# A change to a kernel

A Trainium2 kernel in raw Bass. Each change is traced through the code before it is run; then its result is given, and at the end why.

## The inputs

From the reference program:

~~~python
D_MODEL = 1024
BATCH = 1
SEQ = 256
DEPTH = 2
CHUNK = 64
PE_DIM = 256
EPS = 1e-6
M_HEADS = 4
M_DK = 256
M_DV = 256
M_QK = M_HEADS * M_DK
M_V = M_HEADS * M_DV
CONV_K = 4
R_HEADS = 4
R_DK = 256
R_DV = 512
R_QK = R_HEADS * R_DK
R_V = R_HEADS * R_DV
ROPE_BASE = 10000.0
D_FF = 4 * D_MODEL
IN_SIZES = (M_QK, M_QK, M_V, M_V, M_HEADS, M_HEADS, R_QK, R_QK, R_V, R_V, D_MODEL, D_MODEL)
N_IN = M_QK * 2 + M_V * 2 + M_HEADS * 2 + R_QK * 2 + R_V * 2 + D_MODEL * 2
F_GATE_OFFSET = M_QK * 2 + M_V * 2 + M_HEADS
GLA_HEADS = 4
GLA_VW = D_MODEL // 2
GLA_DV = GLA_VW // GLA_HEADS
GLA_KW = GLA_VW // 2
GLA_DK = GLA_KW // GLA_HEADS
GLA_LORA = 16
GLA_TAU = 16.0
GLA_CHUNK = 64
RWKV_W = D_MODEL - GLA_VW
RWKV_HEAD = 64
RWKV_HEADS = RWKV_W // RWKV_HEAD
RWKV_W_LORA = 32
RWKV_A_LORA = 32
RWKV_G_LORA = 96
RWKV_LNX_EPS = 64e-5
ATT_HEADS = 8
ATT_HEAD = D_MODEL // ATT_HEADS
IDX_HEADS = 8
IDX_DIM = 64
TOPK_MAX = 256
Q_BLOCK = 128
ROPE_THETA = 10000.0
NEG = -1e30
def setup_inputs(seed=0):
    out = dict(first_inputs(seed))
    for name, value in second_inputs(seed + 1).items():
        if name != "x":
            out[name + "_2"] = value
    return out
def setup_inputs(seed=0):
    import zlib
    import numpy as np
    out = dict(_drawn_inputs(seed))
    spreads = {}
    factors = {'conv_b': 5.812,
     'norm3_g': 3.933,
     'gla_a_b_2': 4.439,
     'gla_norm_g_2': 4.668,
     'rwkv_w2_2': 8.0,
     'rwkv_a0_2': 3.334,
     'rwkv_lnx_g_2': 2.856,
     'rwkv_lnx_b_2': 5.013}
    for name, (base, spread) in spreads.items():
        noise = np.random.default_rng([zlib.crc32(name.encode()), seed]).standard_normal(out[name].shape)
        drawn = base * np.exp(spread * noise) if base else spread * noise
        out[name] = __import__('jax').numpy.asarray(drawn.astype(out[name].dtype))
    for name, factor in factors.items():
        out[name] = (out[name] * factor).astype(out[name].dtype)
    return out
~~~

## The kernel

This version passes the check below. Parts that the changes do not touch are left out, as marked.

~~~python
from contextlib import ExitStack
import numpy as np
import concourse.bass as bass
from concourse import mybir
F32 = mybir.dt.float32
F32R = mybir.dt.float32r
U32 = mybir.dt.uint32
ALU = mybir.AluOpType
ACT = mybir.ActivationFunctionType
AXX = mybir.AxisListType.X
P = 128
D = 1024
S = 256
TT = S // P
KD = D // P
LAYERS = 2
CW = 512
KB = 4
TW = KB * CW
RAW = 4
SPLIT = 2
EPS = 1e-6
HEADS = 4
MDV = 256
# ... lines 25 to 31 left out
for _name, _n, _per in ORDER_A:
    for _i in range(_n):
        CHUNK[_name, _i] = _c
        TILE[_name, _i] = _t
        _c, _t = _c + 1, _t + _per
# ... lines 37 to 40 left out
TAKEN = []
# ... lines 42 to 62 left out
CONST_A = {}
# ... lines 64 to 69 left out
CHUNK_T = 64
LEVELS = 6
CONST_B = {}
# ... lines 73 to 81 left out
EVEN, EVEN_OUT, ODD, ODD_OUT = 0, 12, 148, 156
PEER_Q, PEER_UV = (16, 160), (20, 164)
TILES_B = 292
ALPHA = (2 * LAYERS) ** 0.25
LN_EPS, LNX_EPS = 1e-5, 64e-5
GH, GDK, GDV = 4, 64, 128
RH, RN = 8, 64
EW = 512
# ... lines 90 to 92 left out
KEYS, PH, PK = 128, 8, 16
JH = KEYS // 2
PAIRS = JH // 2
GT = 4
HOT = 3
GROUPS = S // GT
EXPERT_PAIRS = 2 * PAIRS
# ... lines 100 to 118 left out
PAIRS_BEFORE = {_h: _p + (_u == UNITS - 1) for _p in GROUPS_IN for _u, _h in GROUPS_IN[_p]}
# ... lines 120 to 122 left out
def mid_groups(p):
    return [g for u, g in GROUPS_IN.get(p, ()) if u < UNITS - 1]
def end_groups(p):
    return [g for u, g in GROUPS_IN.get(p, ()) if u == UNITS - 1]
# ... lines 127 to 142 left out
ORDER_B = [("gqk", EVEN, 1, "act"), ("gv", EVEN + 2, 1, "act"), ("gg", EVEN + 4, 1, "act"), ("r", EVEN + 6, 1, "act"),
           ("k", EVEN + 8, 1, "act"), ("v", EVEN + 10, 1, "act"), ("eout", EVEN_OUT, 2, "dve"), ("pq0", PEER_Q[0], 2, "act"),
           ("oqi", ODD, 1, "dve"), ("okv", ODD + 2, 1, "dve"), ("oq", ODD + 4, 2, "dve"), ("oout", ODD_OUT, 2, "dve"),
           ("pq1", PEER_Q[1], 2, "act")]
CHUNK_B, TILE_B, READ_B = {}, {}, []
for _name, _t, _n, _by in ORDER_B:
    for _i in range(_n):
        CHUNK_B[_name, _i] = len(READ_B)
# ... lines 151 to 160 stand in the diff
G2, W2 = (slice(0, 96), slice(0, EW)), (slice(96, 128), slice(0, EW))
GA2, A2 = (slice(0, 32), slice(EW, EW + 256)), (slice(32, 64), slice(EW, 2 * EW))
EROW = {"gla_g": slice(0, GDV), "lnx_g": slice(GDV, GDV + EW), "lnx_b": slice(GDV + EW, GDV + 2 * EW)}
EROWS = GDV + 2 * EW
HALVES = tuple(slice(t * P, (t + 1) * P) for t in range(TT))
FT = EW // P
GP = GH // 2
CH = P // CHUNK_T
# ... lines 169 to 181 stand in the diff
class Order:
    def __init__(self, eng, own):
        self.eng, self.own, self.count = eng, own, {}
    def __call__(self, ins, signal=None):
        s = self.own if signal is None else signal
        self.count[s] = self.count.get(s, 0) + 1
        ins.then_inc(s, 1)
        self.eng.wait_ge(s, self.count[s])
    def also(self, ins):
        self.count[self.own] = self.count.get(self.own, 0) + 1
        ins.then_inc(self.own, 1)
    def settle(self):
        self.eng.wait_ge(self.own, self.count[self.own])
class Common:
    def __init__(self, nc, ctx, weights):
        def sb(name, shape, dt=F32):
            return ctx.enter_context(nc.sbuf_tensor(name, shape, dt))
# ... lines 199 to 201 left out
        self.raw = sb("raw", [P, RAW, TW])
# ... lines 203 to 208 left out
        self.ident = self.ident_sb[:, :]
        self.psum = [ctx.enter_context(nc.psum_tensor(f"bank{b}", [P, CW], F32)) for b in range(8)]
        self.raw_loaded = [sem(f"raw_loaded{r}") for r in range(RAW)]
        self.hi_ready = sem("hi_ready")
# ... lines 213 to 216 left out
def first_block(nc, ctx, m, x_in, rows, cols, bgate, p_t, w_pe, final_row, identity, consts_a):
    raw, w_hi, w_lo, x, act_hi, act_lo, ident, psum = m.raw, m.w_hi, m.w_lo, m.x, m.act_hi, m.act_lo, m.ident, m.psum
    raw_loaded, hi_ready, lo_ready, tile_used, x_ready = m.raw_loaded, m.hi_ready, m.lo_ready, m.tile_used, m.x_ready
    def sb(name, shape, dt=F32, stack=ctx):
        return stack.enter_context(nc.sbuf_tensor(name, shape, dt))
# ... lines 222 to 225 left out
    def cst(name):
        first, n = CONST_A[name]
        return const_a[:, first:first + n]
# ... lines 229 to 259 left out
    stats = sb("stats", [P, TT, HEADS, 2], F32, memory)
# ... lines 261 to 320 left out
    def wait_read(eng, c):
        by_act, count = TAKEN[c]
        eng.wait_ge(read_act if by_act else read_dve, count)
    with nc.Block() as block:
        @block.sync
        def _(sp):
            sp.dma_start(x[:, :, :], x_in).then_inc(x_loaded, 16)
            for r in range(RAW):
                sp.dma_start(raw[:, r, :], m.weights[r]).then_inc(raw_loaded[r], 16)
            with sp.Fori(1, LAYERS * TILES_A // RAW + 1) as n:
                for r in range(RAW):
                    sp.wait_ge(lo_ready, n * RAW + (r - RAW + 1))
                    sp.dma_start(raw[:, r, :], m.weights[n * RAW + r]).then_inc(raw_loaded[r], 16)
        @block.gpsimd
        def _(pool):
            pool.dma_start(ident, identity).then_inc(const_loaded, 16)
# ... lines 337 to 361 left out
        def _(pe):
# ... lines 363 to 366 left out
            def natural(base, k0, c, per, hi, lo, ready, tiles, half):
                for j in range(per) if tiles is None else tiles:
# ... lines 369 to 373 left out
                    for kk, t in [(n, t) for t in range(TT) for n in range(KB)] if apart else [(n, t) for n in range(KB) for t in range(TT)]:
                        ki = j * KB + kk
                        ts = slice(t * P, (t + 1) * P)
# ... lines 377 to 379 left out
                        if apart and t == 0 and kk == KB - 1:
                            last.then_inc(half, 1)
# ... lines 382 to 406 left out
            with pe.Fori(0, LAYERS) as layer:
# ... lines 408 to 411 left out
                def nat(name, i, hi, lo, ready=None, tiles=None, half=None):
# ... lines 413 to 418 left out
                def by_tile(first):
                    return lambda j: pe.wait_ge(t_lo, first + 2 * (j + 1))
# ... lines 421 to 445 left out
                nc.tensor.matmul(psum[7][:, HEADS:2 * HEADS], cst("cum"), lf[:, 1, :], start=False, stop=True).then_inc(gate_mm, 1)
# ... lines 447 to 533 left out
                for half, (one, two) in enumerate((("ffa1", "ffa2"), ("ffb1", "ffb2"))):
                    for i in range(4):
                        feat(one, i, act_hi, act_lo, by_tile(T_H2) if half == 0 and i == 0 else None)
                    for i in range(2):
                        nat(two, i, mix_hi, mix_lo, lambda j: pe.wait_ge(ff_lo, 4 * half + j + 1), half=half_done if half and i else None)
# ... lines 539 to 717 left out
        def _(dve):
            def split_lo(base, k):
                dve.wait_ge(hi_ready, base + (k + 1))
                nc.vector.tensor_tensor(w_lo[:, k % SPLIT, :], raw[:, k % RAW, :], w_hi[:, k % SPLIT, :].bitcast(F32), ALU.subtract).then_inc(lo_ready, 1)
# ... lines 722 to 725 left out
            with dve.Fori(0, LAYERS) as layer:
# ... lines 727 to 738 left out
                def norm(i, name=None):
# ... lines 740 to 751 left out
                    if i == 0:
                        dve.wait_ge(col_loaded, layer * 32 + 32)
                        dve.wait_ge(gw_split, 1)
                        V.tensor_tensor(gw_lo[:, :, :].rearrange("p k n -> p (k n)"), col[:, COL["gatew"]:COL["gatew"] + 64],
                                        gw_hi[:, :, :].rearrange("p k n -> p (k n)").bitcast(F32), ALU.subtract).then_inc(gw_split, 1)
                    g0 = COL[f"norm{i + 1}"]
                    first = (T_H, T_H2, T_H3)[i]
                    for b in range(KD // 2):
                        dve.wait_ge(t_hi, first + b + 1)
# ... lines 761 to 764 left out
                def mixed(first, k0, banks=range(KD // 2)):
                    for b in banks:
                        dve.wait_ge(t_hi, first + b + 1)
# ... lines 768 to 824 left out
                def statistics(src, t, h):
                    do(V.bn_stats(st6[:, :], src))
                    do(V.bn_aggr(stats[:, t, h, :], st6[:, :]), stats_ready if (t, h) == (TT - 1, HEADS - 1) else None)
# ... lines 828 to 834 left out
                def m_output(h):
                    dve.wait_ge(y_done, h + 1)
                    for t in range(TT):
                        total = psum[6 + t][:, MDV:MDV + 1]
# ... lines 839 to 886 left out
                for i in range(2):
# ... lines 888 to 890 left out
                    for t in range(TT):
                        cs = slice(i * CW, (i + 1) * CW)
# ... lines 893 to 949 left out
                for i in range(2):
# ... lines 951 to 955 left out
                    for t in range(TT):
                        cs = slice(i * CW, (i + 1) * CW)
# ... lines 958 to 961 left out
                def add(name, i, t, signal):
                    cs = slice(i * CW, (i + 1) * CW)
# ... lines 964 to 973 left out
                for half, (one, two) in enumerate((("ffa1", "ffa2"), ("ffb1", "ffb2"))):
                    for i in range(4):
# ... lines 976 to 978 left out
                        dve.wait_ge(ff_hi, 4 * half + i + 1)
                        do(V.tensor_tensor(mix_lo[:, 4 * i:4 * i + 4, :], conv[:, :, :], mix_hi[:, 4 * i:4 * i + 4, :].bitcast(F32), ALU.subtract), ff_lo)
                    for i in range(2):
                        stream(two, i, left=1 if half and i else 0)
                        if half:
                            r = row_of(two, i)
                            for t in range(TT):
                                cs = slice(i * CW, (i + 1) * CW)
# ... lines 987 to 991 left out
                for i in range(2):
                    stream("peg", i, left=i)
                    dve.wait_ge(pe_mm, 1)
                    for t in range(TT):
                        dve.wait_ge(gated, 10 + TT * i + t + 1)
                        cs = slice(i * CW, (i + 1) * CW)
# ... lines 998 to 1010 left out
def second_block(nc, ctx, m, base, erows, ecols, lora_w, side_w, keys, ln_rows, consts_b, spill, out):
    raw, w_hi, w_lo, x, act_hi, act_lo, ident, psum = m.raw, m.w_hi, m.w_lo, m.x, m.act_hi, m.act_lo, m.ident, m.psum
    raw_loaded, hi_ready, lo_ready, tile_used = m.raw_loaded, m.hi_ready, m.lo_ready, m.tile_used
    V, A = nc.vector, nc.scalar
    total = base + TILES_B
    def sb(name, shape, dt=F32, stack=ctx):
        return stack.enter_context(nc.sbuf_tensor(name, shape, dt))
# ... lines 1018 to 1020 left out
    def cst(name):
        first, n = CONST_B[name]
        return const_even[:, first:first + n] if first < CONST_EVEN else const_rest[:, first - CONST_EVEN:first - CONST_EVEN + n]
    small = sb("small", [P, 64])
# ... lines 1025 to 1030 left out
    erow = sb("erow", [P, EROWS], F32, even)
    ecol = sb("ecol", [P, ECOLS], F32, even)
    ymix = sb("ymix", [P, TT, D], F32, even)
    gla = ExitStack()
# ... lines 1035 to 1048 left out
    side_hi = sb("side_hi", [P, KD, 2 * P], F32R, side_scope)
    side_lo = sb("side_lo", [P, KD, 2 * P], F32R, side_scope)
    side_scope.close()
    attn = sb("attn", [P, 2, TT, GP, P], F32, gla)
    state = sb("state", [P, CHUNKS, GP, 2 * P], F32, gla)
    qz = sb("qz", [P, CH, GP, S], F32, gla)
# ... lines 1055 to 1060 stand in the diff
    pinc = sb("pinc", [P, FT, S], F32, rw)
    pinv = sb("pinv", [P, FT, S], F32, rw)
    kk = sb("kk", [P, FT, S], F32, rw)
    kp = sb("kp", [P, FT, S], F32, rw)
    kt = sb("kt", [P, FT, S], F32, rw)
    cw = sb("cw", [P, FT, S], F32, rw)
    pm = sb("pm", [P, FT, S], F32, rw)
    bt = sb("bt", [P, FT, S], F32, rw)
    ar = sb("ar", [P, FT, 2, S], F32, rw)
    lrb = sb("lrb", [P, TT, 2, FT, 2, CHUNK_T], F32, rw)
# ... lines 1071 to 1077 stand in the diff
    r6 = sb("r6", [P, RH, 6], F32, rw)
    rw.close()
    even.close()
    def by_half(buf):
        return buf[:, :, :].rearrange("p f s -> p (f s)").rearrange("p (t e f s) -> p t e f s", t=TT, e=2, f=FT)
    def nat_of(buf):
        return buf[:, :, :].rearrange("p f s -> p (f s)").rearrange("p (t n) -> p t n", t=TT)
    sq = sgw
    nat = {"a": nat_of(cw), "b": nat_of(pm), "k": nat_of(pinv), "v": nat_of(sgw)}
    dd, xx = by_half(asig), by_half(kk)
    zz, tat, uu = nat_of(asig), bt, nat_of(kt)
    norm = ymix[:, :, EW:2 * EW]
    fade = [nat_of(buf)[:, t, :].rearrange("p (f s) -> p f s", f=FT) for buf, t in ((kp, 0), (kp, 1), (kk, 0))]
# ... lines 1091 to 1150 left out
    before = {}
# ... lines 1152 to 1155 left out
        before[_k] = holder.get(buffer[_k])
        holder[buffer[_k]] = _k
    def hi_of(k):
        return w_hi3[:, :] if buffer[k] == SPLIT else w_hi[:, buffer[k], :]
    def lo_of(k):
        return w_lo3[:, :] if buffer[k] == SPLIT else w_lo[:, buffer[k], :]
# ... lines 1162 to 1166 left out
    lo_pool = sem("lo_pool")
# ... lines 1168 to 1177 left out
    even_pe, even_act, even_dve = sem("even_pe"), sem("even_act"), sem("even_dve")
    rw_pe, rw_act, rw_dve = sem("rw_pe"), sem("rw_act"), sem("rw_dve")
    rw_out = sem("rw_out")
    chain_pe, chain_dve = sem("chain_pe"), sem("chain_dve")
# ... lines 1182 to 1205 left out
    def wait_lo(eng, k):
        by_pool, count = LO_COUNT[k - base] if k >= base else (False, k + 1)
        eng.wait_ge(lo_pool if by_pool else lo_ready, count)
    block = ctx.enter_context(nc.Block())
    @block.sync
    def _(sp):
        def stream(first, end, source):
            for k in range(first, end):
                wait_lo(sp, k - RAW)
                sp.dma_start(raw[:, k % RAW, :], m.weights[source + k - first]).then_inc(raw_loaded[k % RAW], 16)
        at = base + RAW
        for layer in range(LAYERS):
            first = base + PEER_UV[layer]
# ... lines 1219 to 1239 left out
    def _(pool):
        pool.dma_start(side_raw[:, :, :], side_w).then_inc(side_loaded, 16)
        pool.dma_start(const_even[:, :], consts_b[:, 0:CONST_EVEN]).then_inc(b_const, 16)
        pool.dma_start(const_rest[:, :], consts_b[:, CONST_EVEN:CONSTS_B]).then_inc(b_const, 16)
        pool.dma_start(lora[:, :], lora_w).then_inc(even_loaded, 16)
        pool.dma_start(ecol[:, :], ecols).then_inc(even_loaded, 16)
        pool.dma_start(erow[:, :], erows.partition_broadcast(P)).then_inc(even_loaded, 16)
# ... lines 1247 to 1276 stand in the diff
            ln_load(2 * layer + 1)
        peer_layer(0)
        pool.wait_ge(x_ready, normed(1, TT - 1))
        ln_load(2)
        pool.wait_ge(att_lo, 2)
        pool.dma_start(keys_sb, keys[1]).then_inc(keys_loaded, 16)
        peer_layer(1)
    @block.tensor
    def _(pe):
        mm = nc.tensor.matmul
# ... lines 1287 to 1289 left out
        def natural(name, i, tiles=(0, 1), split=None, half=None):
# ... lines 1291 to 1293 left out
            for j in tiles:
# ... lines 1295 to 1297 left out
                for kk_, t in [(n, t) for t in range(TT) for n in range(KB)] if apart else [(n, t) for n in range(KB) for t in range(TT)]:
# ... lines 1299 to 1306 left out
                    if apart and t == 0 and ki == KD - 1:
                        last.then_inc(half, 1)
# ... lines 1309 to 1347 left out
        last.then_inc(even_pe, 1)
        natural("gv", 0)
        pe.wait_ge(even_loaded, 48)
        pe.wait_ge(even_act, EVEN_ACT["gates"])
# ... lines 1352 to 1354 left out
        last.then_inc(even_pe, 1)
# ... lines 1356 to 1358 left out
        last.then_inc(even_pe, 1)
        natural("gg", 0)
        pe.wait_ge(even_dve, EVEN_DVE["la"])
        pe.wait_ge(even_act, EVEN_ACT["w"])
# ... lines 1363 to 1365 left out
        last.then_inc(even_pe, 1)
        for t in range(TT):
            last = mm(psum[6 + t][:, :], side_t[G2[0], 0, HALVES[t]], lora[G2[0], G2[1]], start=True, stop=True)
        last.then_inc(even_pe, 1)
        featured("r", 0)
        pe.wait_ge(even_dve, EVEN_DVE["decayed"])
        pe.wait_ge(even_act, EVEN_ACT["a"])
# ... lines 1373 to 1378 left out
        last.then_inc(even_pe, 1)
# ... lines 1380 to 1382 left out
        last.then_inc(even_pe, 1)
        featured("k", 0)
        featured("v", 0)
        def by_act(step, t):
            pe.wait_ge(rw_act, TT * RW_ACT[step] - TT + t + 1)
        def by_dve(step, t):
            pe.wait_ge(rw_dve, TT * RW_DVE[step] - TT + t + 1)
        for t in range(TT):
            by_dve("bonus", t)
# ... lines 1392 to 1398 stand in the diff
        pe.wait_ge(even_act, EVEN_ACT["keys"])
        for t in range(TT):
            for c in range(CH):
                cs = slice(c * CHUNK_T, (c + 1) * CHUNK_T)
                for g in range(GP):
# ... lines 1404 to 1411 stand in the diff
                    if t or c:
                        mm(psum[6 + t][:, g * S:(g + 1) * S], qz[:, c, g, HALVES[t]], state[:, t * CH + c, g, :],
                           start=g == 0 and c == (0 if t else 1), stop=False)
                for e in range(2):
                    last = mm(psum[6 + t][:, g * S + e * GDV:g * S + (e + 1) * GDV], attn[:, e, t, g, :],
                              gv[:, t, g * S + e * GDV:g * S + (e + 1) * GDV], start=False, stop=g == GP - 1 and e == 1)
        last.then_inc(even_pe, 1)
        chunks = [slice(c * CHUNK_T, (c + 1) * CHUNK_T) for c in range(CH)]
        heads = [(e, f) for e in range(2) for f in range(FT)]
        for t in range(TT):
# ... lines 1422 to 1428 stand in the diff
        for t in range(TT):
            by_act("nat", t)
            for n, src in enumerate((bt, kt)):
                for f in range(FT):
                    for c in range(CH):
                        at = slice(t * P + c * CHUNK_T, t * P + (c + 1) * CHUNK_T)
# ... lines 1435 to 1437 left out
            last.then_inc(rw_pe, 1)
        for n in range(LEVELS):
            for t in range(TT):
                by_dve(f"d{n - 1}" if n else "lr", t)
                for e, f in heads:
                    hs = slice((e * FT + f) * CHUNK_T, (e * FT + f + 1) * CHUNK_T)
                    for cs in chunks:
                        last = mm(psum[4 * t][cs, hs], lrb[cs, t, e, f, 0, :], dd[cs, t, e, f, :], start=True, stop=True)
                last.then_inc(rw_pe, 1)
            for t in range(TT):
# ... lines 1448 to 1450 left out
                for e, f in heads:
                    hs = slice((e * FT + f) * CHUNK_T, (e * FT + f + 1) * CHUNK_T)
# ... lines 1453 to 1456 left out
                last.then_inc(rw_pe, 1)
        for t in range(TT):
            by_dve(f"d{LEVELS - 1}", t)
            for f in range(FT):
                for e in range(2):
                    hs, es = slice((2 * f + e) * RN, (2 * f + e + 1) * RN), slice(e * RN, (e + 1) * RN)
# ... lines 1463 to 1466 left out
            last.then_inc(rw_pe, 1)
# ... lines 1468 to 1483 left out
        corrections(0).then_inc(chain_pe, 1)
# ... lines 1485 to 1488 left out
        for n in range(CHUNKS):
            t, c = n // CH, n % CH
            cs, at = chunks[c], slice(n * CHUNK_T, (n + 1) * CHUNK_T)
            grown = psum[4 * t + 2 + c]
            if n:
                pe.wait_ge(chain_dve, 2 * n)
                for f in range(FT):
                    last = mm(psum[4 * t + 1][cs, f * P:(f + 1) * P], tat[:, f, at], s_all[:, n - 1, f, :], start=False, stop=f == FT - 1)
                last.then_inc(chain_pe, 1)
# ... lines 1498 to 1503 left out
            pe.wait_ge(chain_dve, 2 * n + 1)
            if n < CHUNKS - 1:
# ... lines 1506 to 1508 left out
                last.then_inc(chain_pe, 1)
            for f, e, hs in head_of:
                last = mm(psum[4 * t][cs, hs], lrb[cs, t, e, f, 1, :], uu[cs, t, hs], start=False, stop=f == FT - 1 and e == 1)
            if c == CH - 1:
                last.then_inc(rw_pe, 1)
# ... lines 1514 to 1520 left out
        def peer_layer(layer, split):
# ... lines 1522 to 1533 left out
            def gates(g):
# ... lines 1535 to 1562 left out
            def output(o):
                k = tile + output_at(o)
                begin, end = o == 0, o == EXPERT_PAIRS - 1
# ... lines 1566 to 1568 left out
                for t in range(TT):
                    for jj in range(2):
                        cs = slice(jj * S + t * P, jj * S + (t + 1) * P)
# ... lines 1572 to 1652 left out
    def _(act):
        do = Order(act, act_own)
        def split_hi(k):
            if k < total:
                act.wait_ge(raw_loaded[k % RAW], 16 * (k // RAW + 1))
                if before[k] is not None:
                    act.wait_ge(tile_used, before[k] + 1)
                A.activation(hi_of(k), raw[:, k % RAW, :], ACT.Copy).then_inc(hi_ready, 1)
# ... lines 1661 to 1667 left out
        def split_t(first):
            for b in range(KD // 2):
                act.wait_ge(tr_done, first + b + 1)
# ... lines 1671 to 1689 left out
        act.wait_ge(even_pe, EVEN_PE["side"])
        do(A.activation(sh[:, 0:2, 1:], psum[4][:, :].rearrange("p (g s) -> p g s", g=2), ACT.Copy), even_act)
        act.wait_ge(even_dve, EVEN_DVE["side"])
# ... lines 1693 to 1695 left out
        act.wait_ge(even_pe, EVEN_PE["la"])
# ... lines 1697 to 1700 left out
        act.wait_ge(even_pe, EVEN_PE["w"])
# ... lines 1702 to 1711 left out
        act.wait_ge(even_pe, EVEN_PE["g"])
# ... lines 1713 to 1716 left out
        act.wait_ge(even_dve, EVEN_DVE["cumsum"])
# ... lines 1718 to 1720 left out
        def by_pe(step, t):
            act.wait_ge(rw_pe, TT * RW_PE[step] - TT + t + 1)
        def by_dve(step, t):
            act.wait_ge(rw_dve, TT * RW_DVE[step] - TT + t + 1)
        for n, name in enumerate("rkv"):
# ... lines 1726 to 1732 left out
            if n == 0:
                act.wait_ge(even_pe, EVEN_PE["keys"])
                do(A.activation(konat[:, :], psum[6][:, :], ACT.Copy), even_act)
            if n == 1:
                act.wait_ge(even_dve, EVEN_DVE["decayed"])
                for t in range(TT):
                    by_dve("cumsum", t)
                    ts = HALVES[t]
                    do(A.activation(pinc[:, :, ts], cw[:, :, ts], ACT.Exp))
                    do(A.activation(pinv[:, :, ts], cw[:, :, ts], ACT.Exp, scale=-1.0))
# ... lines 1743 to 1754 stand in the diff
            by_pe("nat", t)
            for n, name in enumerate("abkv"):
                do(A.activation(nat[name][:, t, :], psum[4 * t + n][:, :], ACT.Copy), rw_act if n == 3 else None)
        for t in range(TT):
            by_pe("z", t)
# ... lines 1760 to 1773 left out
        def peer_layer(layer, t0):
# ... lines 1775 to 1798 left out
            def stage(g):
                act.wait_ge(applied, g0 + g + 1)
                src = psum[GATE_BANKS[g % len(GATE_BANKS)]][:, :].rearrange("p (j t) -> p j t", t=GT)
                j0, ts = 2 * PAIRS_BEFORE[g], slice(g * GT, (g + 1) * GT)
# ... lines 1803 to 1806 left out
                A.activation(staged[:, s % 2, :, n * GT:(n + 1) * GT], src[:, HELD_J:KEYS, :], ACT.Copy).then_inc(gates_read, 1)
            def upper(o):
# ... lines 1809 to 1815 left out
                if o < HELD:
                    A.activation(c_hi[:, o % 2, :].rearrange("p (j s) -> p j s", j=2), pairs_of(o, 1), ACT.Copy).then_inc(c_hi_ready, 1)
                else:
                    n = 2 * (o - HELD)
                    A.activation(c_hi[:, o % 2, :].rearrange("p (j s t) -> p s j t", j=2, s=SETS), late[:, :, n:n + 2, :], ACT.Copy).then_inc(c_hi_ready, 1)
# ... lines 1821 to 1885 left out
        peer_layer(1, 16)
        layer_norm(3)
    @block.vector
    def _(dve):
        do = Order(dve, dve_own)
# ... lines 1891 to 1897 stand in the diff
            for j in tiles:
                split_lo(base + TILE_B[name, i] + j + SPLIT)
        def taken(name, i):
            dve.wait_ge(tile_used, base + TILE_B[name, i] + 2)
        def bank(name, i, t):
            return psum[2 * (CHUNK_B[name, i] % 2) + t]
        def split_t(first):
            for b in range(KD // 2):
                dve.wait_ge(tr_hi, first + b + 1)
# ... lines 1907 to 1947 left out
        dve.wait_ge(even_act, EVEN_ACT["side"])
        shift(lambda f: side_t[:, f, :], 2, lambda f: ecolumn("mu_side", f), even_dve)
        stream("gv", 0)
        dve.wait_ge(even_act, EVEN_ACT["lnexp"])
# ... lines 1952 to 1962 left out
        def by_act(step, t):
            dve.wait_ge(rw_act, TT * RW_ACT[step] - TT + t + 1)
        def by_pe(step, t):
            dve.wait_ge(rw_pe, TT * RW_PE[step] - TT + t + 1)
        dve.wait_ge(even_act, EVEN_ACT["w"])
        for t in range(TT):
            ts = HALVES[t]
# ... lines 1970 to 1975 left out
            do(V.tensor_scalar(rkind[:, f, :], cst("half"), ecolumn("r_k", f), None, ALU.mult))
        dve.wait_ge(even_act, EVEN_ACT["decays"])
        do(V.scalar_tensor_tensor(out=qin[:, :, :], in0=gqk[:, 0:2, :], scalar=GDK ** -0.5, in1=eb[:, :, :], op0=ALU.mult, op1=ALU.mult))
# ... lines 1979 to 1986 left out
        for n, name in enumerate("rkv"):
# ... lines 1988 to 1990 left out
            if n == 0:
                upto = cst("upto")
                dve.wait_ge(even_pe, EVEN_PE["keys"])
# ... lines 1994 to 1996 left out
            if n == 1:
                for t in range(TT):
                    ts = HALVES[t]
                    for f in range(FT):
                        do.also(V.tensor_scalar(kk[:, f, ts], k[:, f, ts], ecolumn("k_k", f), None, ALU.mult))
                        do.also(V.tensor_scalar(kp[:, f, ts], asig[:, f, ts], -1.0, ecolumn("k_a", f), ALU.add, ALU.mult))
                    do.settle()
# ... lines 2004 to 2009 stand in the diff
                do(V.tensor_tensor(state[:, c + 1, g, :], psum[c][:, g * S:(g + 1) * S], cst("diag2"), ALU.mult))
                if c:
# ... lines 2012 to 2044 stand in the diff
                do.also(V.tensor_copy(buf[:, t, :, :, :].rearrange("p e f s -> p (e f) s"), bcast(eye.unsqueeze(1), [P, RH, CHUNK_T])))
        for n in range(2):
            end = (n + 1) * CHUNK_T - 1
            do.also(V.tensor_tensor(fade[n], bcast(cst("same_head").unsqueeze(1), [P, FT, P]), bcast(pinc[:, :, end:end + 1], [P, FT, P]), ALU.mult))
        do.settle()
        for t in range(TT):
            by_pe("lr", t)
            for n, dst in enumerate((lrb, lrk)):
                for e in range(2):
                    ins = V.tensor_tensor(dst[:, t, e, :, :, :].rearrange("p f a s -> p f (a s)"), psum[4 * t + 2 * n + e][:, :].rearrange("p (f s) -> p f s", f=FT),
                                          bcast(cst("strict_upto").unsqueeze(1), [P, FT, P]), ALU.mult)
                    do.also(ins) if n == 0 or e == 0 else do(ins, rw_dve)
        for n in range(LEVELS):
            level = cst("levels")[:, n * CHUNK_T:(n + 1) * CHUNK_T]
            for t in range(TT):
# ... lines 2060 to 2065 stand in the diff
                    do(V.tensor_tensor(all_of(dd), all_of(dd), all_of(xx), ALU.add))
                    first = lrb[:, t, :, :, 0, :].rearrange("p e f s -> p (e f) s")
                    heads_of = dt_[:, t, :, :, :].rearrange("p e f s -> p (e f) s")
                    do(V.tensor_tensor(all_of(xx).rearrange("p (h s) -> p h s", h=RH), first, bcast(cst("level0_t").unsqueeze(1), [P, RH, CHUNK_T]), ALU.mult))
                    do(V.tensor_tensor(heads_of, heads_of, all_of(xx).rearrange("p (h s) -> p h s", h=RH), ALU.add), rw_dve)
                    continue
# ... lines 2072 to 2077 left out
        for t in range(TT):
            yo = ymix[:, t, EW:2 * EW]
            for h in range(RH):
                hs = slice(h * RN, (h + 1) * RN)
                do.also(V.scalar_tensor_tensor(out=yo[:, hs], in0=nat["v"][:, t, hs], scalar=bonus[:, t, h:h + 1], in1=erow[:, EROW["lnx_b"]][:, hs],
                                               op0=ALU.mult, op1=ALU.add))
            do.settle()
# ... lines 2085 to 2101 stand in the diff
            do.settle()
            for h in range(RH):
# ... lines 2104 to 2119 stand in the diff
        for t in range(TT):
            residual(t, 0, bank("eout", 0, t)[:, :], read_dve if t else None)
        stream("eout", 1, (0,))
        layer_norm(0, base + TILE_B["eout", 1] + 2,
                   lambda t: residual(t, 1, bank("eout", 1, t)[:, :], read_dve if t else None))
        def peer_layer(layer, t0):
# ... lines 2126 to 2173 left out
            def one_hot(g):
# ... lines 2175 to 2177 left out
                for keys_at, dst in ((1, hot_j), (0, hot_i)):
                    ins = V.tensor_tensor(dst[:, g % HOT, :, :], bcast(psum[0][:, 0:KEYS].unsqueeze(1), [P, GT, KEYS]),
                                          bcast(ijg[:, keys_at, tok].unsqueeze(2), [P, GT, KEYS]), ALU.is_equal)
                ins.then_inc(hot_eq, 1)
# ... lines 2182 to 2200 left out
            def lower(o):
# ... lines 2202 to 2209 left out
                V.tensor_tensor(halves(c_lo[:, o % 2, :]), src, halves(c_hi[:, o % 2, :]).bitcast(F32), ALU.subtract).then_inc(c_lo_ready, 1)
# ... lines 2211 to 2312 left out
        for t in range(TT):
# ... lines 2314 to 2328 left out
            for hh in range(2):
                hs = slice(4 * hh, 4 * hh + 4)
# ... lines 2331 to 2382 left out
        both = {"mqk": ("mq", "mk"), "rqk": ("rq", "rk")}
        part = lambda name: np.concatenate([w_in[:, at[n]] for n in both.get(name, (name,))], 1)
# ... lines 2385 to 2433 left out
    for first in range(0, KEYS // 2, PAIRS):
# ... lines 2435 to 2443 left out
    side = np.concatenate([gl, wl, gal, zeros(D, 16), al, zeros(D, 64)], 1)
# ... lines 2445 to 2452 left out
    keys = zeros(LAYERS, 2, 64, PH, 2, KEYS)
# ... lines 2454 to 2476 left out
    arrays, first = _first_block_arrays(i)
# ... lines 2478 to 2487 left out
~~~

## The check

Each version is built for the chip and then run in the instruction-level simulator with its race detector on. The run must end, and the outputs must be finite and agree with the reference within bounds. A version can fail by a data race, a semaphore race, a deadlock, NaN or inf, wrong values, a read of memory that it has not written, or a refusal by the build. The simulator fills memory that was never written with NaN and refuses most reads of bytes that still belong to an earlier tile. The race detector takes semaphore waits and drains, with what follows from them, as order. Queue order serves between TensorE's matmuls and transposes, except in the row-tile case below; on another engine it does not order a compute instruction's write after an earlier compute instruction's read, whatever the distance. It also counts as data races, when nothing orders them, two engines on one PSUM bank and 32-partition quadrant, reads included; two matmuls from different row tiles of one tiling mode into one bank and quadrant; and two Pool instructions in which different Q7 cores both read or both write the same 16 partitions, the cores being counted from each operand's start partition. A wait on an engine's compute instruction covers its earlier compute instructions. Most reads of SBUF or PSUM bytes last written under another tensor's name are refused, padding included.

## Change 1, to the kernel above

~~~diff
--- before.py
+++ after.py
@@ -151,10 +151,11 @@
         TILE_B[_name, _i] = _t + 2 * _i
         READ_B.append((_by, 1 + sum(b == _by for b, _ in READ_B)))
 LO_BY_POOL = set(range(2, 25)) | set(range(27, HELD, 2))
+MIX_LO_BY_POOL = (EVEN_OUT, EVEN_OUT + 1)
 LO_COUNT = {}
 _counts = {True: 0, False: LAYERS * TILES_A}
 for _t in range(TILES_B):
-    _by = any(_t - _first in LO_BY_POOL for _first in PEER_UV)
+    _by = _t in MIX_LO_BY_POOL or any(_t - _first in LO_BY_POOL for _first in PEER_UV)
     _counts[_by] += 1
     LO_COUNT[_t] = (_by, _counts[_by])
 LORA = 1024
@@ -169,13 +170,13 @@
 def steps(*names):
     return {name: i + 1 for i, name in enumerate(names)}
 EVEN_PE = steps("side", "la", "w", "a", "g", "scores", "keys", "kv", "o")
-EVEN_ACT = steps("side", "gates", "lnexp", "w", "a", "decays", "keys", "square", "std")
+EVEN_ACT = steps("side", "gates", "lnexp", "w", "a", "decays", "keys", "copied", "std")
 EVEN_DVE = steps("side", "la", "cumsum", "decayed", "scores", "states", "gla")
 CHUNKS = TT * CH
 LEVEL_STEPS = [f"{s}{n}" for n in range(LEVELS) for s in "xd"]
-RW_PE = steps("bonus", "nat", "lr", "x0", *LEVEL_STEPS[2:], "z", "y")
+RW_PE = steps("bonus", "norm", "nat", "lr", "x0", *LEVEL_STEPS[2:], "z", "y")
 RW_ACT = steps("decays", "norm", "nat", "z", "std")
-RW_DVE = steps("cumsum", "bonus", "tilde", "lr", *LEVEL_STEPS, "stats")
+RW_DVE = steps("cumsum", "bonus", "norm", "tilde", "lr", *LEVEL_STEPS, "stats")
 ODD_PE = steps("it", "index0", "index1", "qt", "logits0", "pt0", "o0", "logits1", "pt1", "o1")
 ODD_ACT = steps("it", "index0", "index1", "qt", "exp0", "pt0", "exp1", "pt1")
 ODD_DVE = steps("turned", "kib", "rope", "logits0", "probs0", "logits1", "probs1")
@@ -1055,6 +1056,7 @@
     eb = sb("eb", [P, GP, S], F32, gla)
     en = sb("en", [P, GP, S], F32, gla)
     gv = sb("gv", [P, TT, EW], F32, gla)
+    gap2 = sb("gap2", [P, (CHUNKS - 1) * FT * P - TT * EW], F32, gla)
     gsil = sb("gsil", [P, TT, EW], F32, gla)
     gla.close()
     rw = ExitStack()
@@ -1071,7 +1073,8 @@
     lrk = sb("lrk", [P, TT, 2, FT, 2, CHUNK_T], F32, rw)
     dt_ = sb("dt_", [P, TT, 2, FT, CHUNK_T], F32, rw)
     s_all = sb("s_all", [P, CHUNKS - 1, FT, P], F32, rw)
-    gap2 = sb("gap2", [P, 2 * TT * EW - (CHUNKS - 1) * FT * P], F32, rw)
+    gap3 = sb("gap3", [P, TT * EW + FT], F32, rw)
+    rnorm = sb("rnorm", [P, TT, RH], F32, rw)
     rstat = sb("rstat", [P, TT, RH, 2], F32, rw)
     rkind = sb("rkind", [P, FT, 2], F32, rw)
     bonus = sb("bonus", [P, TT, RH], F32, rw)
@@ -1247,30 +1250,32 @@
         def ln_load(n):
             pool.dma_start(ln_rows_at[n][:, 0, :], ln_rows[2 * n].partition_broadcast(P)).then_inc(ln_loaded, 16)
             pool.dma_start(ln_rows_at[n][:, 1, :], ln_rows[2 * n + 1].partition_broadcast(P)).then_inc(ln_loaded, 16)
+        def lo(k):
+            pool.wait_ge(hi_ready, k + 1)
+            nc.gpsimd.tensor_tensor(lo_of(k), raw[:, k % RAW, :], hi_of(k).bitcast(F32), ALU.subtract).then_inc(lo_pool, 1)
+        pool.wait_ge(rw_pe, TT * RW_PE["z"])
+        for k in MIX_LO_BY_POOL:
+            lo(base + k)
         pool.wait_ge(tr_lo, 8)
         ln_load(0)
         pool.dma_start(keys_sb, keys[0]).then_inc(keys_loaded, 16)
         def peer_layer(layer):
             first, g0 = base + PEER_UV[layer], GROUPS * layer
-            def lo(q):
-                k = first + q
-                pool.wait_ge(hi_ready, k + 1)
-                nc.gpsimd.tensor_tensor(lo_of(k), raw[:, k % RAW, :], hi_of(k).bitcast(F32), ALU.subtract).then_inc(lo_pool, 1)
             def weigh(g):
                 pool.wait_ge(hot_eq, g0 + g + 1)
                 at = hot_j[:, g % HOT, :, :]
                 nc.gpsimd.tensor_tensor(at, at, ijg[:, 2, g * GT:(g + 1) * GT].unsqueeze(2).broadcast_to([P, GT, KEYS]), ALU.mult).then_inc(hot_ready, 1)
             for q in range(FIRST_GATED):
                 if q in LO_BY_POOL:
-                    lo(q)
+                    lo(first + q)
             for g in range(HOT):
                 weigh(g)
             for p in range(FIRST_GATED, LAST_GATED + 1):
-                for n, g in enumerate(mid_groups(p) + end_groups(p)):
+                if p + 1 in LO_BY_POOL:
+                    lo(first + p + 1)
+                for g in mid_groups(p) + end_groups(p):
                     if g + HOT < GROUPS:
                         weigh(g + HOT)
-                    if n == 0 and p + 1 in LO_BY_POOL:
-                        lo(p + 1)
             pool.wait_ge(gates_done, GROUPS * (layer + 1))
             for b in range(2):
                 pool.wait_ge(spilled[b], 16 * (SETS // 2) * (layer + 1))
@@ -1392,7 +1397,7 @@
             for f in range(FT):
                 mm(psum[7][:, t * RH + 2 * f:t * RH + 2 * f + 2], kt[:, f, HALVES[t]], rkind[:, f, :], start=True, stop=True)
             for f in range(FT):
-                last = mm(psum[4 + t][:, f * P:(f + 1) * P], cst("same_head"), sq[:, f, HALVES[t]], start=True, stop=True)
+                last = mm(psum[7][:, (TT + t) * RH + 2 * f:(TT + t) * RH + 2 * f + 2], sq[:, f, HALVES[t]], cst("half"), start=True, stop=True)
             last.then_inc(rw_pe, 1)
         wait_read(pe, CHUNK_B["v", 0])
         wait_read(pe, CHUNK_B["k", 0])
@@ -1404,8 +1409,12 @@
                     last = mm(psum[2 * t + c][:, g * S:(g + 1) * S], konat[cs, (t * GP + g) * P:(t * GP + g + 1) * P],
                               gv[cs, t, g * S:(g + 1) * S], start=True, stop=True)
         last.then_inc(even_pe, 1)
+        for t in range(TT):
+            by_dve("norm", t)
+            for f in range(FT):
+                last = nc.tensor.transpose(psum[4 + t][:, f * P:(f + 1) * P], norm[:, t, f * P:(f + 1) * P], ident)
+            last.then_inc(rw_pe, 1)
         pe.wait_ge(even_dve, EVEN_DVE["states"])
-        by_dve("tilde", 0)
         for t in range(TT):
             for g in range(GP):
                 for c in range(CH):
@@ -1422,7 +1431,7 @@
             by_dve("tilde", t)
             for n, src in enumerate((ar[:, :, 0, HALVES[t]], bt[:, :, HALVES[t]], kt[:, :, HALVES[t]], rkv[:, 2, :, HALVES[t]])):
                 if t and n == 2:
-                    pe.wait_ge(even_dve, EVEN_DVE["gla"])
+                    pe.wait_ge(even_act, EVEN_ACT["copied"])
                 for f in range(FT):
                     last = nc.tensor.transpose(psum[4 * t + n][:, f * P:(f + 1) * P], src[:, f, :], ident)
             last.then_inc(rw_pe, 1)
@@ -1743,12 +1752,13 @@
                     do(A.activation(pm[:, :, ts], pm[:, :, ts], ACT.Exp), rw_act)
         for t in range(TT):
             by_pe("bonus", t)
-            do(A.activation(norm[:, t, :], psum[4 + t][:, :], ACT.Sqrt), rw_act)
+            do(A.activation(rnorm[:, t, :], psum[7][:, (TT + t) * RH:(TT + t + 1) * RH], ACT.Sqrt), rw_act)
         act.wait_ge(even_pe, EVEN_PE["o"])
         for t in range(TT):
+            do(A.activation(ymix[:, t, 0:EW], psum[6 + t][:, :], ACT.Copy), even_act if t else None)
+        for t in range(TT):
             for h in range(GH):
-                ins = A.activation(en[:, 0, 0:GDV], psum[6 + t][:, h * GDV:(h + 1) * GDV], ACT.Square, accum_out=small[:, t * GH + h:t * GH + h + 1])
-                do(ins, even_act if t == TT - 1 and h == GH - 1 else None)
+                do(A.activation(en[:, 0, 0:GDV], ymix[:, t, h * GDV:(h + 1) * GDV], ACT.Square, accum_out=small[:, t * GH + h:t * GH + h + 1]))
         do(A.activation(small[:, 8:16], small[:, 0:8], ACT.Sqrt, scale=1.0 / GDV, bias=cst("ln_eps")), even_act)
         by_dve("tilde", TT - 1)
         for t in range(TT):
@@ -1891,7 +1901,7 @@
         def bcast(ap, shape):
             return ap.broadcast_to(shape)
         def split_lo(k):
-            if k < total:
+            if k < total and not LO_COUNT[k - base][0]:
                 dve.wait_ge(hi_ready, k + 1)
                 V.tensor_tensor(lo_of(k), raw[:, k % RAW, :], hi_of(k).bitcast(F32), ALU.subtract).then_inc(lo_ready, 1)
         def stream(name, i, tiles=(0, 1)):
@@ -2004,6 +2014,14 @@
                     do.also(V.tensor_tensor(sq[:, :, ts], kk[:, :, ts], kk[:, :, ts], ALU.mult))
                     do(V.scalar_tensor_tensor(out=kp[:, :, ts], in0=kp[:, :, ts], scalar=1.0, in1=k[:, :, ts], op0=ALU.add, op1=ALU.mult))
                     do(V.tensor_tensor(kt[:, :, ts], r[:, :, ts], kp[:, :, ts], ALU.mult), rw_dve)
+        for t in range(TT):
+            by_act("norm", t)
+            if t == 0:
+                by_pe("bonus", TT - 1)
+                do.also(V.tensor_copy(bonus[:, :, :], psum[7][:, 0:TT * RH].rearrange("p (t h) -> p t h", t=TT)))
+            do(V.tensor_scalar(rnorm[:, t, :], rnorm[:, t, :], 1e-12, None, ALU.max))
+            do(V.reciprocal(rnorm[:, t, :], rnorm[:, t, :]))
+            do(V.tensor_copy(norm[:, t, :].rearrange("p (h n) -> p h n", h=RH), bcast(rnorm[:, t, :].unsqueeze(2), [P, RH, RN])), rw_dve)
         dve.wait_ge(even_pe, EVEN_PE["kv"])
         for c in range(CH * TT - 1):
             for g in range(GP):
@@ -2012,33 +2030,31 @@
                     do(V.scalar_tensor_tensor(out=state[:, c + 1, g, :], in0=state[:, c, g, :], scalar=eb[:, g, (c + 1) * CHUNK_T - 1:(c + 1) * CHUNK_T],
                                               in1=state[:, c + 1, g, :], op0=ALU.mult, op1=ALU.add),
                        even_dve if c == CH * TT - 2 and g == GP - 1 else None)
-        def gla_out():
-            dve.wait_ge(even_act, EVEN_ACT["std"])
-            do(V.reciprocal(small[:, 8:16], small[:, 8:16]))
-            for t in range(TT):
-                for h in range(GH):
-                    hs = slice(h * GDV, (h + 1) * GDV)
-                    do(V.scalar_tensor_tensor(out=ymix[:, t, hs], in0=psum[6 + t][:, hs], scalar=small[:, 8 + t * GH + h:9 + t * GH + h],
-                                              in1=erow[:, EROW["gla_g"]], op0=ALU.mult, op1=ALU.mult))
+        def gla_out(n):
+            t, part = n // 3, n % 3
+            if part == 0:
+                dve.wait_ge(even_act, EVEN_ACT["std"])
+                if t == 0:
+                    do(V.reciprocal(small[:, 8:16], small[:, 8:16]))
+            if part == 2:
                 do(V.tensor_tensor(ymix[:, t, 0:EW], ymix[:, t, 0:EW], gsil[:, t, :], ALU.mult), even_dve if t else None)
+                return
+            for h in (2 * part, 2 * part + 1):
+                hs = slice(h * GDV, (h + 1) * GDV)
+                do.also(V.scalar_tensor_tensor(out=ymix[:, t, hs], in0=ymix[:, t, hs], scalar=small[:, 8 + t * GH + h:9 + t * GH + h],
+                                               in1=erow[:, EROW["gla_g"]], op0=ALU.mult, op1=ALU.mult))
+            do.settle()
         for t in range(TT):
             ts = HALVES[t]
             by_act("decays", t)
             do.also(V.tensor_tensor(ar[:, :, 1, ts], r[:, :, ts], pinc[:, :, ts], ALU.mult))
-            by_act("norm", t)
-            if t == 0:
-                by_act("norm", TT - 1)
-                do.also(V.tensor_copy(bonus[:, :, :], psum[7][:, 0:TT * RH].rearrange("p (t h) -> p t h", t=TT)))
-            n0 = norm[:, t, :]
-            do(V.tensor_scalar(n0, n0, 1e-12, None, ALU.max))
-            do(V.reciprocal(n0, n0))
-            do(V.tensor_tensor(kk[:, :, ts], kk[:, :, ts], n0.rearrange("p (f s) -> p f s", f=FT), ALU.mult))
+            by_pe("norm", t)
+            do(V.tensor_tensor(kk[:, :, ts], kk[:, :, ts], psum[4 + t][:, :].rearrange("p (f s) -> p f s", f=FT), ALU.mult))
             do.also(V.scalar_tensor_tensor(out=ar[:, :, 0, ts], in0=kk[:, :, ts], scalar=-1.0, in1=pm[:, :, ts], op0=ALU.mult, op1=ALU.mult))
             do(V.tensor_tensor(bt[:, :, ts], kk[:, :, ts], asig[:, :, ts], ALU.mult))
             do.also(V.tensor_tensor(bt[:, :, ts], bt[:, :, ts], pinv[:, :, ts], ALU.mult))
             do.settle()
             do(V.tensor_tensor(kt[:, :, ts], kp[:, :, ts], pinv[:, :, ts], ALU.mult), rw_dve)
-        gla_out()
         eye = cst("eye64")
         for t in range(TT):
             for buf in (dd, dt_):
@@ -2060,6 +2076,7 @@
                 by_pe(f"x{n}", t)
                 do(V.tensor_tensor(xx[:, t, :, :, :].rearrange("p e f s -> p (e f) s"), psum[4 * t][:, :].rearrange("p (h s) -> p h s", h=RH),
                                    bcast(level.unsqueeze(1), [P, RH, CHUNK_T]), ALU.mult), rw_dve)
+            gla_out(n)
             for t in range(TT):
                 all_of = lambda buf: buf[:, t, :, :, :].rearrange("p e f s -> p (e f s)")
                 if n == 0:
@@ -2085,17 +2102,7 @@
             do(V.tensor_tensor(yo, yo, gnat[:, t, :], ALU.mult))
             do.also(V.tensor_tensor(gnat[:, t, :], gnat[:, t, :], erow[:, EROW["lnx_g"]], ALU.mult))
         do.settle()
-        end = (CHUNKS - 1) * CHUNK_T - 1
-        do(V.tensor_tensor(fade[2], bcast(cst("same_head").unsqueeze(1), [P, FT, P]), bcast(pinc[:, :, end:end + 1], [P, FT, P]), ALU.mult))
-        for n in range(CHUNKS):
-            t, c = n // CH, n % CH
-            cs = slice(c * CHUNK_T, (c + 1) * CHUNK_T)
-            dve.wait_ge(chain_pe, 2 * n + 1)
-            do(V.tensor_copy(uu[cs, t, :], psum[4 * t + 1][cs, :]), chain_dve)
-            if n < CHUNKS - 1:
-                dve.wait_ge(chain_pe, 2 * n + 2)
-                do(V.tensor_tensor(s_all[:, n, :, :], psum[4 * t + 2 + c][:, :].rearrange("p (f s) -> p f s", f=FT), fade[n], ALU.mult), chain_dve)
-        for t in range(TT):
+        def statistics(t):
             by_pe("y", t)
             for h in range(RH):
                 do.also(V.bn_stats(r6[:, h, :], psum[4 * t][:, h * RN:(h + 1) * RN]))
@@ -2104,16 +2111,38 @@
                 ins = V.bn_aggr(rstat[:, t, h, :], r6[:, h, :])
                 do.also(ins) if h < RH - 1 else do(ins, rw_dve)
             do.settle()
+        def centre(t):
             by_act("std", t)
             do(V.reciprocal(small[:, 16 + 8 * t:24 + 8 * t], small[:, 8 * t:8 * t + 8]))
-            yo = ymix[:, t, EW:2 * EW]
             for h in range(RH):
                 hs = slice(h * RN, (h + 1) * RN)
                 do.also(V.tensor_scalar(centred[:, t, hs], psum[4 * t][:, hs], rstat[:, t, h, 0:1], small[:, 16 + 8 * t + h:17 + 8 * t + h],
                                         ALU.subtract, ALU.mult))
             do.settle()
+        def finish(t):
+            yo = ymix[:, t, EW:2 * EW]
             do(V.tensor_tensor(centred[:, t, :], centred[:, t, :], gnat[:, t, :], ALU.mult))
             do(V.tensor_tensor(yo, yo, centred[:, t, :], ALU.add), rw_out)
+        for n in range(CHUNKS):
+            t, c = n // CH, n % CH
+            cs = slice(c * CHUNK_T, (c + 1) * CHUNK_T)
+            dve.wait_ge(chain_pe, 2 * n + 1)
+            do(V.tensor_copy(uu[cs, t, :], psum[4 * t + 1][cs, :]), chain_dve)
+            if n == 0:
+                end = (CHUNKS - 1) * CHUNK_T - 1
+                do.also(V.tensor_tensor(fade[2], bcast(cst("same_head").unsqueeze(1), [P, FT, P]), bcast(pinc[:, :, end:end + 1], [P, FT, P]), ALU.mult))
+            if n == 2:
+                centre(0)
+            if n < CHUNKS - 1:
+                dve.wait_ge(chain_pe, 2 * n + 2)
+                do(V.tensor_tensor(s_all[:, n, :, :], psum[4 * t + 2 + c][:, :].rearrange("p (f s) -> p f s", f=FT), fade[n], ALU.mult), chain_dve)
+            if n == 1:
+                statistics(0)
+            if n == 2:
+                finish(0)
+        statistics(1)
+        centre(1)
+        finish(1)
         split_t(4)
         stream("eout", 0)
         taken("eout", 0)
~~~

### Trace

1. The diff, in order.
   - `MIX_LO_BY_POOL` moves the low split of even tiles 12 and 13 to Pool and feeds `LO_COUNT` (`lo_pool`, `lo_ready`).
   - The step tables rename `square` to `copied` and add "norm" to `RW_PE` and `RW_DVE`.
   - `gap2` is moved, and `gap3` and `rnorm` are added in SBUF.
   - Pool gets a shared `lo`, a wait for "z", and `lo` placed before `weigh` in the peer loop.
   - PE puts the squared norms in `psum[7]` columns 16 to 31, and transposes `norm` into `psum[4 + t]`. It drops `by_dve("tilde", 0)`, and its wait for "gla" becomes a wait for "copied".
   - ACT takes the root from `psum[7]` into `rnorm`, and copies `psum[6 + t]` into `ymix`.
   - DVE skips Pool's tiles in `split_lo`, builds `norm` from `rnorm`, reads `psum[4 + t]`, splits `gla_out` into six parts, and interleaves half 0's final work with the chain.

2. Low-split counts. `_counts` adds one per tile to either Pool or DVE, and DVE skips exactly the tiles where `LO_COUNT[k - base][0]` is true. Tiles 12 and 13 become `lo_pool` 1 and 2, and every later Pool count moves up by two through the same table. Pool issues them in that order, ahead of the peer tiles. The operands are SBUF only, and the instruction is the one that Pool already runs for the peer tiles, so they are legal on Pool.

3. Can Pool's wait for "z" block the producers of z? z needs tiles up to v (10 and 11), whose low parts stay on DVE. SP needs low 12 only to refill `raw` for tile 16, and z does not use that tile. The wait closes.

4. Numbers of the rw semaphores. `RW_PE`: bonus 1 and 2, norm 3 and 4, nat 5 and 6. PE's code raises them as bonus, norm, nat, so they agree. `RW_DVE`: cumsum 1 and 2, bonus 3 and 4, norm 5 and 6, tilde 7 and 8. DVE's loops run in that order. `RW_ACT` is unchanged: decays 1 and 2, norm 3 and 4.

5. Space of `gsil` and `s_all`. `s_all` has 3 * 4 * 128 = 1536 floats; `gv` has 1024, and the new `gap2` has 1536 - 1024 = 512. `gsil` therefore starts 1536 floats after `gv`. `gap3` is 1024 + 4, so `rnorm` starts at least 2564 floats after the start of `s_all`. If `gv` and `s_all` start together, `gsil` ends at 2560 and is clear of both. The absolute starts depend on lines left out. The growth is about 532 floats in rw and 512 in gla, both small.

6. The values of the new norm. `sq[:, f, HALVES[t]]` is the stationary operand, with features on partitions. `cst("half")` is the two-column moving operand that also forms `rkind`. The output is [time, 2] at head 2f + e. The broadcast writes head h to columns 64h to 64h + 63, and the transpose of block f returns [feature, time] as `kk` needs. The arithmetic is consistent.

7. Who touches `psum[7]` now? For each t PE runs
   `mm(psum[7][:, t * RH + 2 * f:...], kt...)` and `mm(psum[7][:, (TT + t) * RH + 2 * f:...], sq...)`, then `last.then_inc(rw_pe, 1)`.
   For t = 0 the columns are 0 to 7 and 16 to 23, and `rw_pe` becomes 1. For t = 1 they are 8 to 15 and 24 to 31, and `rw_pe` becomes 2. All 128 partitions are written.

8. Does ACT's read at t = 0 stay clear of PE's writes at t = 1? ACT runs `by_pe("bonus", t)`, which is 2 * 1 - 2 + 0 + 1 = 1, and then reads `psum[7][:, 16:24]`. After its first increment PE waits only for `by_dve("bonus", 1)`, `rw_dve` at least 4. DVE raises that in its n == 1 branch, right after the squares and `kt`, with no wait in the printed lines for ACT's norm. Nothing orders PE's t = 1 matmuls behind ACT's first root, and nothing makes that root wait for `rw_pe` 2. Both are on bank 7, all four quadrants. Formerly ACT read `psum[4 + t]`, a separate bank for each half, while PE wrote `psum[5]` and `psum[7]`. The Trainium skill's PSUM page says that a TensorE write and a ScalarE read on one bank and quadrant collide, disjoint columns included. This pair is open.

9. Does DVE's copy of the bonus stay clear of ACT? At t = 0 DVE runs `by_act("norm", 0)`, `rw_act` at least 3, then `by_pe("bonus", TT - 1)`, `rw_pe` at least 2, and then
   `V.tensor_copy(bonus[:, :, :], psum[7][:, 0:TT * RH]...)`.
   ACT at t = 1 waits for the same `rw_pe` 2 and reads `psum[7][:, 24:32]`, raising `rw_act` to 4 on completion. DVE asks for 4 only at its own t = 1, after the copy. The removed block had `by_act("norm", TT - 1)` ahead of this copy; that wait has gone. Two readers of one bank on two engines are thus unordered too, and the same page counts read against read.

10. The remaining PSUM uses. PE's `norm` transposes fill `psum[4]` and `psum[5]`, and DVE reads each after `by_pe("norm", t)`. PE's nat transposes reuse the banks after `by_dve("tilde", t)`, except that at t = 0 they also fill `psum[0]` to `psum[3]` and write no bank 5. At t = 1, banks 6 and 7 wait for "copied", which ACT raises after its last copy from bank 7. These close.

11. `gla_out(n)` for n = 0 to 5 does half 0 in n = 0 to 2 and half 1 in n = 3 to 5. It reads `ymix` after "std", which follows ACT's copies and squares. `s_all` is written only after all six, and `gsil` is no longer under it. `centre(0)` at n = 2 reads `psum[0]` after PE's "y" for half 0, and the chain is by then in banks 4 to 7. No collision shows.

12. Pool's peer order, `lo` before `weigh`, could matter only through lines left out; nothing printed shows a cycle.

13. Weighing. Steps 8 and 9 are missing orders in the semaphore graph, present whatever the timing, and both are met well before any output is produced. No build fault, hang or wrong value was found ahead of them. The forecast is a PSUM bank conflict on bank 7, first between PE's second-half matmuls and ACT's first root, and then between ACT's second root and DVE's bonus copy.

Verdict before the run: it fails with a data race (chance of passing: 4 in 100).

### Result

The version failed with a data race.

~~~text
PsumBankConflict: PSUM bank conflict (core 0): PE WRITE(bank7) and the earlier Activation READ(bank7) both use PSUM bank 7, partitions 0-31, and nothing orders them: the earlier instruction is Activation instruction #625 and engine PE is only synchronized with Activation instructions through #614.
Prior Instruction I-20865 : ACT Activation wait:S[rw_pe]>=1 out=[dt.float32@rnorm_set:[[16, 128], [1, 8]]] in=[dt.float32@bank7_set+16:[[512, 128], [1, 8]], 0, 1, 0] func=ActivationFunctionType.Sqrt  update:S[rw_act]++1
Current Instruction I-8316 :  PE Matmult wait:S[rw_dve]>=4 out=[dt.float32@bank7_set+8:[[512, 128], [1, 2]]] in=[dt.float32@rkind_set:[[8, 128], [1, 2]], dt.float32@kt_set+128:[[1024, 128], [1, 128]]] start_tensor_calc=True stop_tensor_calc=True tile_size=(128, 128) tile_position=(0, 0) 
~~~

## Trying a fix

Step 8 found it: `bank7_set+16`, behind `rw_pe` 1, is ACT's first root; `bank7_set+8`, behind `rw_dve` 4, is PE's second-half bonus matmul. ACT must wait for the last "bonus" in both halves. Step 9's pair needs the dropped `by_act("norm", TT - 1)` back before DVE's copy.

~~~diff
--- before.py
+++ after.py
@@ -1752,5 +1752,5 @@
                     do(A.activation(pm[:, :, ts], pm[:, :, ts], ACT.Exp), rw_act)
         for t in range(TT):
-            by_pe("bonus", t)
+            by_pe("bonus", TT - 1)
             do(A.activation(rnorm[:, t, :], psum[7][:, (TT + t) * RH:(TT + t + 1) * RH], ACT.Sqrt), rw_act)
         act.wait_ge(even_pe, EVEN_PE["o"])
@@ -2018,5 +2018,5 @@
             by_act("norm", t)
             if t == 0:
-                by_pe("bonus", TT - 1)
+                by_act("norm", TT - 1)
                 do.also(V.tensor_copy(bonus[:, :, :], psum[7][:, 0:TT * RH].rearrange("p (t h) -> p t h", t=TT)))
             do(V.tensor_scalar(rnorm[:, t, :], rnorm[:, t, :], 1e-12, None, ALU.max))
~~~

Bank 7 now passes from PE (`rw_pe` 2) to ACT's two roots (`rw_act` 4), then to DVE's copy, and back to PE through `by_dve("norm", t)`. No cycle arises: PE's second bonus needs only `rw_dve` 4, raised before DVE waits for a root. No count or space changes. The remaining risk is a later fault in the chain interleaving, Pool's moved splits or the buffers behind left-out lines. Chance of passing: 77 in 100.

The patched version failed with a data race.

~~~text
RaceCondition: Single-core race (core 0)
WRITE(dt_) without proper synchronization with prior op READ(qz) which is PE instruction #7418, but this WRITE is only synchronized with PE instructions through #7406.
Prior Instruction I-8357 :  PE Matmult out=[dt.float32@bank7_set+256:[[512, 128], [1, 256]]] in=[dt.float32@state_set+1792:[[2048, 128], [1, 256]], dt.float32@qz_set+896:[[1024, 128], [1, 128]]] start_tensor_calc=False stop_tensor_calc=False tile_size=(128, 128) tile_position=(0, 0) 
Current Instruction I-23227 : DVE TensorCopy out=[dt.float32@dt__set:[[1024, 128], [1, 512]]] in=[dt.float32@const_even_set+1024:[[1410, 128], [0, 8], [1, 64]]]  update:S[b_dve_own]++1
~~~

### A second try, on top of the first

The first fault is gone and another that it hid shows: the `psum[7]` report is replaced by one about SBUF. DVE's `TensorCopy` of `eye` into `dt_` overwrites `qz`, whose columns from 896 PE's matmul #7418 reads in the "o" loop; DVE is synchronized with PE through #7406 only. `qz` lies in `gla`, `dt_` in `rw`, and they overlap. Formerly `gla_out()` stood before the `eye` loop, and its wait for `EVEN_ACT["std"]`, which ACT raises after waiting for "o", covered PE's reads. The change moved that wait into the level loop, behind the copies. Waiting for "std" there again is better than waiting for "o": `en` follows `qz` and `eb`, so `dt_` likely overlaps it too, and ACT's squares write `en` after "o".

~~~diff
--- before.py
+++ after.py
@@ -2056,4 +2056,5 @@
             do.settle()
             do(V.tensor_tensor(kt[:, :, ts], kp[:, :, ts], pinv[:, :, ts], ALU.mult), rw_dve)
+        dve.wait_ge(even_act, EVEN_ACT["std"])
         eye = cst("eye64")
         for t in range(TT):
~~~

"std" follows ACT's copies and squares, and those follow PE's "o", so the `dt_` copies come after the reads of `qz` and any write of `en`. The wait closes: "o" needs DVE's "norm" and "states", both raised earlier, and nothing after the `eye` loop. `gla_out` stays split in six parts. No count or space changes. A third fault could still sit in the chain, where the place of `centred` is left out, or in Pool's splits. Chance of passing: 77 in 100.

The patched version passed the check.

The pass bears out both orders in the simulator; the patched version was not run on a chip. The patch cures both faults and keeps the change's parts. It gives up overlaps, among them ACT's first root beside PE's second-half bonus matmuls, DVE's bonus copy and first-half `norm` beside ACT's second root, and the `eye` copies and first two `fade` products beside PE's "o" matmuls and ACT's copies and squares. That `dt_` also overlaps `en` was not shown: the message shows only its overlap with `qz`, and the exact starts rest on left-out lines; no run tested "o" alone in place of "std".

## Why change 1 failed

The first rule comes from the check's text and the skill's PSUM page: two engines may not be on one bank and quadrant unordered, even at disjoint columns. Formerly ACT's roots read banks 4 and 5, so the first shared no bank with PE's second-half matmuls and the second shared none with DVE's bonus copy; `by_act("norm", TT - 1)` then ordered that copy behind PE's bonus matmuls. A chip is exposed too: the page measured PSUM_COLLISION and wrong reads when such accesses overlap. Whether these would overlap in time is not run.

The second rule is the check's order for a write after an earlier read by another engine: a semaphore path has to join the two, also where SBUF is reused under another name.

The trace in hindsight. Step 8 decided the first failure. Step 9's pair follows from the code, but no message shows it; both were mended in one try. The trace did not ask what `gla_out()` had ordered where it stood: step 11 checked the six parts' own reads and `s_all` over `gsil`, not the `eye` copies left ahead of them. Step 5 reasoned from the case that `gv` and `s_all` start together. The second message speaks against that case: the 1024 floats of `dt_`, just before `s_all`, would then lie exactly over `eb` and `en` and be clear of `qz`. The absolute starts and step 12 rest on left-out lines; the patched version's pass suggests both are harmless in the simulator. Step 10 is wrong in a detail that changes nothing: at t = 0 the nat transposes fill `psum[0]` to `psum[3]` only, not those banks in addition to others.

To carry over. When per-half results move from separate PSUM banks into columns of one bank, check that every two accesses to that bank by different engines in the same 32-partition quadrant are ordered, one way or the other, reads included. A semaphore per half that sufficed for separate banks may not suffice. When a block that begins with a wait is moved later, check which of the lines it leaves behind relied on that wait.
